# A change to a kernel

A Trainium2 kernel in Tile. Each change is traced through the code before it is run; then its result is given, and at the end why.

## The inputs

From the reference program:

~~~python
D_MODEL = 1024
BATCH = 1
SEQ = 512
DEPTH = 2
DEC_BATCH = 1
DEC_SEQ = 1024
PAST_LEN = 128
HEAD_DIM = 64
GRID_W = 64
A_HEADS = 8
A_KV_HEADS = 2
A_ROPE_THETA = 10000.0
A_Q_BLOCK = 128
B_HEADS = 8
B_PATTERNS = ((128, 1), (512, 4), (2048, 16))
B_ROPE_THETA = 500000.0
B_ROPE_DIMS = HEAD_DIM // 4
B_Q_BLOCK = 64
C_HEADS = 12
C_WIN_H = 8
C_WIN_W = 16
D_GROUPS = 4
D_GROUP_DIM = 64
A_WIDTH = A_HEADS * HEAD_DIM
A_KV_WIDTH = A_KV_HEADS * HEAD_DIM
B_WIDTH = B_HEADS * HEAD_DIM
C_WIDTH = C_HEADS * HEAD_DIM
D_WIDTH = D_GROUPS * D_GROUP_DIM
AB_SPLITS = (A_WIDTH, A_KV_WIDTH, A_KV_WIDTH, A_WIDTH, B_WIDTH, B_WIDTH, B_WIDTH, B_WIDTH)
AB_IN = sum(AB_SPLITS)
AB_OUT = A_WIDTH + B_WIDTH
CD_SPLITS = (C_WIDTH, C_WIDTH, C_WIDTH, C_WIDTH, D_WIDTH, D_WIDTH)
CD_IN = sum(CD_SPLITS)
CD_OUT = C_WIDTH + D_WIDTH
N_EVEN = (DEPTH + 1) // 2
N_ODD = DEPTH // 2
EPS = 1e-6
NEG_INF = -1e30
kernel_name = 'hybrid_bidir_encoder_two_groups'
_drawn_inputs = setup_inputs
def setup_inputs(seed: int = 0) -> dict:
    key = jax.random.key(seed)
    ks = jax.random.split(key, 16)
    f32 = jnp.float32
    d = D_MODEL
    return {
        'x_prompt': jax.random.normal(ks[0], (BATCH, SEQ, d), f32),
        'x_sample': jax.random.normal(ks[1], (DEC_BATCH, DEC_SEQ, d), f32),
        'c_prompt': jax.random.normal(ks[2], (BATCH, d), f32),
        'c_sample': jax.random.normal(ks[3], (DEC_BATCH, d), f32),
        'pre_g': 1.0 + 0.1 * jax.random.normal(ks[4], (DEPTH, d), f32),
        'post_g': 1.0 + 0.1 * jax.random.normal(ks[5], (DEPTH, d), f32),
        'ada_w': 0.3 * d ** -0.5 * jax.random.normal(ks[6], (DEPTH, d, 3 * d), f32),
        'ada_b': 0.01 * jax.random.normal(ks[7], (DEPTH, 3 * d), f32),
        'w_in_ab': d ** -0.5 * jax.random.normal(ks[8], (N_EVEN, d, AB_IN), f32),
        'w_out_ab': AB_OUT ** -0.5 * jax.random.normal(ks[9], (N_EVEN, AB_OUT, d), f32),
        'qn_a': 1.0 + 0.1 * jax.random.normal(ks[10], (N_EVEN, HEAD_DIM), f32),
        'kn_a': 1.0 + 0.1 * jax.random.normal(ks[11], (N_EVEN, HEAD_DIM), f32),
        'w_in_cd': d ** -0.5 * jax.random.normal(ks[12], (N_ODD, d, CD_IN), f32),
        'w_out_cd': CD_OUT ** -0.5 * jax.random.normal(ks[13], (N_ODD, CD_OUT, d), f32),
        'rpb_c': 0.1 * jax.random.normal(ks[14], (N_ODD, C_HEADS, 2 * C_WIN_H - 1, 2 * C_WIN_W - 1), f32),
        'lin_d': D_WIDTH ** -0.5 * jax.random.normal(ks[15], (N_ODD, D_WIDTH, D_WIDTH), f32),
    }
def setup_inputs(seed=0):
    import zlib
    import numpy as np
    out = dict(_drawn_inputs(seed))
    spreads = {}
    factors = {'ada_b': 3.288, 'qn_a': 8.0, 'kn_a': 8.0, 'rpb_c': 8.0}
    for name, (base, spread) in spreads.items():
        noise = np.random.default_rng([zlib.crc32(name.encode()), seed]).standard_normal(out[name].shape)
        drawn = base * np.exp(spread * noise) if base else spread * noise
        out[name] = __import__('jax').numpy.asarray(drawn.astype(out[name].dtype))
    for name, factor in factors.items():
        out[name] = (out[name] * factor).astype(out[name].dtype)
    return out
~~~

## The kernel

This version passes the check below. Parts that the changes do not touch are left out, as marked.

~~~python
from contextlib import ExitStack
import numpy as np
import concourse.bass as bass
import concourse.tile as tile
from concourse import mybir
from concourse._compat import with_exitstack
from concourse.masks import make_identity
F32 = mybir.dt.float32
F32R = mybir.dt.float32r
AF = mybir.ActivationFunctionType
ALU = mybir.AluOpType
AX = mybir.AxisListType
PSUM = bass.MemoryType.PSUM
DRAM = bass.MemoryType.DRAM
P = 128
D = 1024
KC = D // P
HD = 64
EPS = 1e-6
# ... lines 20 to 28 stand in the diff
class Group:
    def __init__(self, name, idx, S, u0):
        self.name, self.idx, self.S = name, idx, S
        self.NT = S // P
        self.U = S // 512
        self.u0 = u0
        self.n = S // 4
        self.hf = self.n // P
        self.rows = S // GRID
        self.nhalf = self.rows // 8
def groups():
    return [Group("s", 1, 1024, 0), Group("p", 0, 512, 2)]
def rope(pos, dim, theta):
    inv = (np.float32(theta) ** (-np.arange(0, dim, 2, dtype=np.float32) / np.float32(dim))).astype(np.float32)
    ang = pos.astype(np.float32)[:, None] * inv[None, :]
    return np.cos(ang).astype(np.float32), np.sin(ang).astype(np.float32)
def constants():
    c = {}
    for g in groups():
        S = g.S
        p = np.arange(S)
        t = 4 * (P * (p // 512) + p % P) + p % 512 // P
        cr, sr = rope(t // GRID, HD // 2, 10000.0)
        cc, sc = rope(t % GRID, HD // 2, 10000.0)
        cb, sb = rope(t, HD // 4, 500000.0)
        tab = np.concatenate([cr, cr, cc, cc, -sr, sr, -sc, sc, cb, cb, -sb, sb], 1)
        c["rope_" + g.name] = tab.reshape(g.NT, P, 160).transpose(1, 0, 2)
        H = S // 2
        k = np.arange(S)
        norm = 0.5 / np.sqrt(S * 64.0)
        cs = np.cos(2 * np.pi * ((np.arange(H)[:, None] * k[None, :]) % S) / S) * norm
        sn = -np.sin(2 * np.pi * ((np.arange(H)[:, None] * k[None, :]) % S) / S) * norm
        sn[0] = np.cos(np.pi * k) * norm
        b = np.arange(S).reshape(S // 512, 8, 4, 16).transpose(0, 2, 1, 3).reshape(-1)
        c["dft_" + g.name] = np.concatenate([cs, sn], 0)[:, b]
# ... lines 64 to 71 left out
    with np.errstate(divide="ignore"):
        cls = np.where(cnt > 0, np.log(np.maximum(cnt, 1e-9)), BIG)
    c["mask_b"] = np.concatenate([F0, J1, J0, J1, J0, L1, cls], 1)
    rr, jj = np.arange(P) // 16, np.arange(P) % 16
    mc = []
    for h in range(2):
        r0 = np.clip(8 * h + rr - 4, 0, 8)[:, None]
        kr = 4 * h + np.arange(12)[None, :]
        mc.append(np.where((kr >= r0) & (kr < r0 + 8), 0.0, BIG))
    for i in (0, 1, 3):
        c0 = np.clip(16 * i + jj - 8, 0, GRID - 16)[:, None]
        kc = 16 * i - 8 + np.arange(32)[None, :]
        mc.append(np.where((kc >= c0) & (kc < c0 + 16), 0.0, BIG))
    c["mask_c"] = np.concatenate(mc, 1)
    q = np.arange(64)
    ang = 2 * np.pi * ((q[:, None] * q[None, :]) % 64) / 64
    bd = np.zeros((2, P, P))
    for s in (0, 64):
        bd[0, s:s + 64, s:s + 64] = np.cos(ang)
        bd[1, s:s + 64, s:s + 64] = np.sin(ang)
    c["chan"] = bd.transpose(1, 0, 2)
    return {k: np.ascontiguousarray(v.astype(np.float32)) for k, v in c.items()}
class Body:
    def __init__(self, ctx, tc, aps, outs, dbg=None):
        self.ctx, self.tc, self.nc = ctx, tc, tc.nc
        self.a, self.o = aps, outs
        self.G = groups()
# ... lines 99 to 104 stand in the diff
    def mm(self, out, l, r, start, stop):
        self.nc.tensor.matmul(out, l, r, start=start, stop=stop, skip_group_check=True)
    def tr(self, out, in_):
        k = in_.shape[0]
        self.nc.tensor.transpose(out, in_, self.ident[:k, :k])
    def rsqrt(self, pool, ss, scale, w, name):
        nc = self.nc
        t = pool.tile([P, w], F32, tag="rs_t", name=name + "t", bufs=3)
        nc.vector.tensor_scalar(t, ss, scale, EPS, op0=ALU.mult, op1=ALU.add)
        r = pool.tile([P, w], F32, tag="rs_r", name=name + "r", bufs=4)
        nc.gpsimd.tensor_tensor(r, t, self.mhalf[:, :w], op=ALU.pow)
        return r
    def setup(self):
        nc, tc, ctx = self.nc, self.tc, self.ctx
        self.cp = cp = ctx.enter_context(tc.tile_pool(name="const", bufs=1))
        self.ps = ps = ctx.enter_context(tc.tile_pool(name="ps", bufs=2, space=PSUM))
        self.dr = dr = ctx.enter_context(tc.tile_pool(name="dr", bufs=1, space=DRAM))
        self.ident = cp.tile([P, P], F32, name="ident")
        make_identity(nc, self.ident)
        self.mhalf = cp.tile([P, 8], F32, name="mhalf")
        nc.vector.memset(self.mhalf, -0.5)
# ... lines 126 to 133 stand in the diff
        nc.vector.scalar_tensor_tensor(t2, th, 1.0, cT, op0=ALU.add, op1=ALU.mult)
        self.sc = cp.tile([P, KC, 32], F32, name="sc")
        nc.vector.memset(self.sc, 0.0)
        nc.vector.tensor_scalar_mul(self.sc[:, :, 0:2], t2.rearrange("p g j -> p j g"), 0.5)
        self.sel = cp.tile([P, 2], F32, name="sel")
        nc.vector.tensor_add(self.sel, self.ident[:, 0:2], self.ident[:, 32:34])
        nc.vector.tensor_add(self.sel, self.sel, self.ident[:, 64:66])
        nc.vector.tensor_add(self.sel, self.sel, self.ident[:, 96:98])
        self.adb = cp.tile([P, 2, 3, KC], F32, name="adb")
        self.x1 = {}
        for g in self.G:
            for h in range(g.hf):
                self.x1[g.name, h] = dr.tile([512, D], F32, name=f"x1_{g.name}{h}")
        self.modd = [dr.tile([2, D], F32, name=f"mod{l}") for l in range(2)]
        self.mod = cp.tile([P, 2, 2, KC, 2], F32, name="mod")
    def pD(self, name):
        return self.ps.tile([P, 512], F32, tag="D", name=name, bufs=DB)
# ... lines 151 to 156 left out
    def adaln(self, l, c, tag="x", slots=XB):
        nc, pool = self.nc, self.sb
        o = c * 512
        row, col = o // D, o % D
        aw = self.a["ada_w"][l].rearrange("(p j) e -> p j e", p=P)
        ps = self.pD(f"ada{l}{c}")
        for j in range(0, KC, 2):
            wt = pool.tile([P, 2, 512], F32, tag=tag, name=f"aw{l}{c}{j}", bufs=slots)
            self.dma(wt, aw[:, j:j + 2, o:o + 512])
            for k in range(2):
                q = 32 * ((j + k) % 4)
                self.nc.tensor.matmul(ps[q:q + 32, :], self.sc[:, j + k, :], wt[:, k], start=(j < 4), stop=(j >= 4),
                                      tile_position=(0, q), skip_group_check=True)
        parts = pool.tile([P, 2, 512], F32, tag="sp", name=f"mod{l}{c}", bufs=SPB)
        nc.scalar.copy(parts[:, 0], ps)
        if row == 2:
            mt = parts[0:2, 1]
            b = pool.tile([2, 2, 512], F32, tag="sp", name=f"mob{l}{c}", bufs=SPB)
            self.dma(b[:, 0], self.a["ada_b"][l:l + 1, o:o + 512].to_broadcast([2, 512]))
            self.dma(b[:, 1], self.a["post_g"][l:l + 1, col:col + 512].to_broadcast([2, 512]))
            po = self.pD(f"adg{l}{c}")[0:2]
            self.mm(po, self.sel, parts[:, 0], True, True)
            nc.vector.tensor_add(mt, po, b[:, 0])
            nc.vector.tensor_mul(mt, mt, b[:, 1])
            self.dma(self.modd[l][:, col:col + 512], mt)
            return
        pt = self.pD(f"adt{l}{c}")[:, 0:8].rearrange("p (k g) -> p k g", g=2)
        for k in range(4):
            self.mm(pt[:, k], parts[:, 0, k * P:(k + 1) * P], self.sel, True, True)
        ks = slice(4 * (c % 2), 4 * (c % 2) + 4)
        mod = self.mod[:, l, row, ks, :]
        nc.vector.tensor_add(mod, pt, self.adb[:, l, row, ks].unsqueeze(2).to_broadcast([P, 4, 2]))
        if row == 1:
            nc.vector.scalar_tensor_tensor(mod, mod, 1.0, self.adb[:, l, 2, ks].unsqueeze(2).to_broadcast([P, 4, 2]),
                                           op0=ALU.add, op1=ALU.mult)
    def gate_row(self, l, g, nm):
        t = self.sb.tile([P, D], F32, tag="row", name="row" + nm, bufs=RB)
        self.dma(t, self.modd[l][g.idx:g.idx + 1, :].to_broadcast([P, D]))
# ... lines 195 to 203 left out
    def operand(self, nm, c):
        return (self.sb.tile([P, 2, 512], F32R, tag="hh", name=f"hh{nm}{c}", bufs=HB),
                self.sb.tile([P, 2, 512], F32R, tag="hl", name=f"hl{nm}{c}", bufs=HB))
    def s1_norm(self, l, u, ys=None):
# ... lines 208 to 210 left out
        for j in range(4):
            i = 4 * gu + j
            nm = f"{l}{u}{j}"
            if ys:
                x = ys[j]
            else:
                x = pool.tile([P, D], F32, tag="x", name="x" + nm, bufs=XB)
# ... lines 218 to 224 left out
            r = self.rsqrt(pool, s1, 1.0 / D, 1, "r" + nm)
            nc.vector.tensor_scalar_mul(x, x, r)
            xs.append(x)
# ... lines 228 to 233 left out
    def s1_part(self, l, u, xs, H, n, pts={}, classes=False, alloc=None):
        nc = self.nc
        g, _ = self.unit_of[u]
        for c in range(len(H[0]), len(H[0]) + n):
            hh, hl = self.operand(f"{l}{u}", c)
            for e in range(2):
# ... lines 240 to 246 left out
                if e == 0:
                    nc.scalar.activation(tv, pt, AF.Identity, scale=scale, bias=shift)
                    nc.vector.tensor_copy(hh[:, e], t)
                    nc.vector.tensor_sub(hl[:, e], t, hh[:, e])
                else:
                    nc.vector.tensor_scalar(tv, pt, scale, shift, op0=ALU.mult, op1=ALU.add)
                    nc.scalar.copy(hh[:, e], t)
                    nc.gpsimd.tensor_sub(hl[:, e], t, hh[:, e])
            H[0].append(hh)
            H[1].append(hl)
    def s1(self, l, u):
        H = [], []
        self.s1_part(l, u, self.s1_norm(l, u), H, 4)
        return H
    def s1_steps(self, l, u, ys=None):
        H, xs = ([], []), self.s1_norm(l, u, ys)
        return H, lambda n: self.s1_part(l, u, xs, H, n, classes=ys is not None, alloc=(self.pT, self.pS))
    def w_pair(self, shape, name):
        self.wn += 1
        if self.wx and self.wn % (WB + WX) >= WB:
            pool, tag, bufs = self.wx, "wx", WX
        else:
            pool, tag, bufs = self.sb, "w", WB
        return [pool.tile(shape, F32R, tag=tag + x, name=f"w{x}{name}", bufs=bufs) for x in "hl"]
    def load_w(self, src, name, dve=()):
        nc, pool = self.nc, self.sb
        nc_ = src.shape[1]
        v = src.rearrange("(k p) c -> p k c", p=P)
        his, los = [], []
        for c in range(KC // 2):
            st = pool.tile([P, 2, nc_], F32, tag="ws", name=f"ws{name}{c}", bufs=WSB)
            self.dma(st, v[:, 2 * c:2 * c + 2, :])
            hi, lo = self.w_pair([P, 2, nc_], f"{name}{c}")
            nc.scalar.copy(hi, st)
            (nc.vector if c in dve else nc.gpsimd).tensor_sub(lo, st, hi)
            his.append(hi)
            los.append(lo)
        return his, los
# ... lines 285 to 291 stand in the diff
            rh, rl = his[k // 2][:, k % 2, :], los[k // 2][:, k % 2, :]
            self.mm(ps[:, t], lh, rh, n == 0, False)
            self.mm(ps[:, t], lh, rl, False, False)
            self.mm(ps[:, t], ll, rh, False, k == KC - 1)
    def chan_gemm(self, ps, H, w, c, blocks=False):
        hh, hl = H
        his, los = w
        o = ps.rearrange("p (i r j) -> p i r j", r=8, i=4) if blocks else ps
        for k in range(KC):
            lh, ll = (t[k // 2][:, k % 2, c * P:(c + 1) * P] for t in (his, los))
            rh, rl = (t[k // 2][:, k % 2, :] for t in (hh, hl))
            if blocks:
                rh, rl = (t.rearrange("p (r i j) -> p i r j", r=8, i=4) for t in (rh, rl))
            self.mm(o, lh, rh, k == 0, False)
            self.mm(o, lh, rl, False, False)
            self.mm(o, ll, rh, False, k == KC - 1)
    def spill_hl(self, ps, dst, u, scale, nm, classes=False):
        nc = self.nc
        st = self.sb.tile([P, 2, 512], F32R, tag="sp", name="sp" + nm, bufs=SPB)
# ... lines 311 to 322 left out
    def spill_v(self, ps, nh, dsts, nm):
        nc = self.nc
        st = self.sb.tile([P, 2, nh, P], F32R, tag="sp", name="vst" + nm, bufs=SPB)
# ... lines 326 to 332 left out
    def spill_v1(self, ps, nm):
        st = self.sb.tile([P, 2, 512], F32, tag="sp", name="vst" + nm, bufs=SPB)[:, :, 0:256]
        self.nc.scalar.mul(st, ps, 0.5)
        return st
    def spill_gate(self, ps, dst, nm):
        nc = self.nc
        st = self.sb.tile([P, 2, 512], F32, tag="sp", name="gt" + nm, bufs=SPB)
# ... lines 340 to 342 left out
    def qk_a(self, ps, nh, tab, dst, nm):
        nc, pool = self.nc, self.l0
# ... lines 345 to 362 left out
    def qk_b(self, ps, nh, tab, dst, nm):
        nc, pool = self.nc, self.l0
# ... lines 365 to 373 left out
    def scratch0(self):
        dr = self.dr
        self.qd, self.kd, self.vd, self.gd, self.md = {}, {}, {}, {}, {}
        for g in self.G:
            n = g.name
            for p in range(8):
                self.qd[0, n, p] = dr.tile([2, P, g.S], F32R, name=f"q0{n}{p}")
            for p in [0, 4, 5, 6, 7]:
                self.kd[0, n, p] = dr.tile([2, P, g.S], F32R, name=f"k0{n}{p}")
            self.vd[0, n, "a"] = dr.tile([g.S, 2, P], F32R, name=f"va0{n}")
            for q in range(2):
                self.vd[0, n, q] = dr.tile([g.S, 256], F32, name=f"vb0{n}{q}")
            for l in range(2):
                for u in range(g.U):
                    for k in range(KC):
# ... lines 389 to 399 stand in the diff
            self.rope_b(g)
        if kind == "kva":
            self.rope_a(g, 1)
        elif kind == "qa0":
            self.rope_a(g, 0)
        for u in us:
            self.s2_0_unit(Hs[u], u, w, typ, q, f"{kind}{u}")
    def s2_0_unit(self, H, u, w, typ, q, nm):
        pool = self.l0
        g, gu = self.unit_of[u]
        n = g.name
        if typ in ("ga", "gb"):
            for c in range(2):
                ps = self.pD(f"g{nm}{c}")
                self.chan_gemm(ps, H, w, c)
                self.flush()
                p = 2 * q + c + (4 if typ == "gb" else 0)
# ... lines 417 to 419 left out
        for jp in range(2):
            i = 4 * gu + 2 * jp
            ps = self.pD(f"t{nm}{jp}").rearrange("p (t c) -> p t c", t=2)
            self.tok_gemm(ps, H, w, jp)
            if jp == FLUSH:
                self.flush()
            if typ == "vb":
                dst = self.vd[0, n, q].rearrange("(r a) d -> r a d", r=4)[2 * jp:2 * jp + 2, P * gu:P * gu + P]
                self.dma(dst.rearrange("t p d -> p t d"), self.spill_v1(ps, f"{nm}{jp}"))
                continue
            js = slice(i, i + 2)
            t = pool.tile([P, 2, 256], F32, tag="qt", name=f"qt{nm}{jp}", bufs=QTB)
            toks.append(t)
            if typ == "kva":
                dst = self.vd[0, n, "a"][i * P:(i + 2) * P].rearrange("(t p) h d -> p t h d", t=2)
                self.spill_v(ps[:, :, 128:256], 2, [(dst, slice(0, 2))], f"{nm}{jp}")
                self.qk_a(ps[:, :, 0:128], 2, self.tab[:, js], t[:, :, 0:128], f"{nm}{jp}")
            elif typ == "qa":
                self.qk_a(ps, 4, self.tab[:, js], t, f"{nm}{jp}")
            else:
                self.qk_b(ps, 4, self.tabb[:, js], t, f"{nm}{jp}")
        if typ == "vb":
            return
        def finish():
            for c in range(1 if typ == "kva" else 2):
                pt = self.pD(f"qT{nm}{c}")
                for j in range(4):
                    o = pt[:, j * P:(j + 1) * P]
                    if typ == "qb":
                        o = pt.rearrange("p (t r a) -> p r t a", t=4, r=4)[:, j]
                    self.tr(o, toks[j // 2][:, j % 2, c * P:(c + 1) * P])
                if typ == "kva":
                    self.spill_hl(pt, self.kd[0, n, 0], gu, 1.0, nm)
                elif typ == "kb":
                    self.spill_hl(pt, self.kd[0, n, 4 + 2 * q + c], gu, 1.0, f"{nm}{c}", g.U > 1)
                else:
                    self.spill_hl(pt, self.qd[0, n, 2 * q + c + (4 if typ == "qb" else 0)], gu, 0.125, f"{nm}{c}")
        self.late.append(finish)
# ... lines 458 to 461 left out
    def rope_a(self, g, w):
        nc = self.nc
        t = self.l0.tile([P, g.NT, P], F32, name=f"rope{g.name}{w}", tag="rope", bufs=1)
# ... lines 465 to 473 left out
    def rope_b(self, g):
        self.tabb = self.l0.tile([P, g.NT, 32], F32, name=f"ropeb{g.name}", tag="ropeb", bufs=1)
        self.dma(self.tabb, self.a["rope_" + g.name][:, :, P:160])
    def load_q(self, src, row, u, name, twice=False):
        q = []
        for i, x in enumerate("hl"):
            t = self.sb.tile([P, 512], F32R, tag="q" + x, name=f"q{x}{name}", bufs=QB)
# ... lines 481 to 486 left out
            q.append(t)
        return q
    def load_k(self, src, row, S, name):
        k = self.sb.tile([P, S], F32R, tag="k", name="k" + name, bufs=KB)
        self.dma(k, src[:, row:row + HD, :])
        return k
# ... lines 493 to 495 left out
    def split_pt(self, pt, nm, w=512, rows=P):
        nc, pool = self.nc, self.sb
        h = pool.tile([P, 512], F32R, tag="pth", name="pth" + nm, bufs=PTB)
        nc.scalar.copy(h[:rows, :w], pt[:rows, :w])
        lo = pool.tile([P, 512], F32R, tag="ptl", name="ptl" + nm, bufs=PTB)
# ... lines 501 to 505 left out
    def copy_pt(self, pt, nm, w=512, rows=P):
        self.np += 1
        t = self.sb.tile([P, 512], F32, tag="pt" + "hl"[self.np % 2], name="ptc" + nm, bufs=PTB)
        (self.nc.vector.tensor_copy if self.np % PTD == 0 else self.nc.scalar.copy)(t[:rows, :w], pt[:rows, :w])
# ... lines 510 to 513 left out
    def fold(self, po, nm, w=512, view=None):
        nc = self.nc
        of = self.sb.tile([P, 512], F32, tag="ofin", name="of" + nm, bufs=FB)
# ... lines 517 to 522 left out
    def attn_a(self, g, kv):
# ... lines 524 to 526 left out
        km = self.load_k(self.kd[0, n, 0], HD * kv, S, f"a{n}{kv}")
        Vs = []
        for c in range(nh):
            V = pool.tile([P, 4, P], F32R, tag="V", name=f"Va{n}{kv}{c}", bufs=VB)
            self.dma(V, self.vd[0, n, "a"][512 * c:512 * c + 512, kv, :].rearrange("(t p) d -> p t d", p=P))
            Vs.append(V)
        for head in range(4 * kv, 4 * kv + 4):
            pr, hh = head // 2, head % 2
            for qp in range(NT // 2):
                if qp % 2 == 0:
                    q = self.load_q(self.qd[0, n, pr], HD * hh, qp // 2, f"a{n}{head}{qp}")
                nm = f"a{n}{head}{qp}"
                es = []
                for t in range(2):
# ... lines 541 to 543 left out
                    for c in range(nh):
                        ps = self.pS(f"s{nm}{t}{c}")
                        cs = slice(512 * c, 512 * c + 512)
                        self.qk(ps, q, slice(qi * P, (qi + 1) * P), km[:, cs])
                        nc.vector.tensor_reduce(mx[:, c:c + 1], ps, op=ALU.max, axis=AX.X, negate=True)
                        pss.append(ps)
# ... lines 550 to 553 left out
                    e = pool.tile([P, 1024], F32, tag="e", name=f"e{nm}{t}", bufs=EB)
# ... lines 555 to 565 left out
                    es.append(e)
# ... lines 567 to 579 left out
                self.dma(self.md[0, n, pr][HD * hh:HD * hh + HD, qp * 256:(qp + 1) * 256], of)
# ... lines 581 to 583 left out
    def load_vb(self, g, h, pr, nm):
        pool, n, nn = self.sb, g.name, g.n
        vsrc = self.vd[0, n, (pr - 4) // 2][:, P * (pr % 2):P * (pr % 2) + P]
        V1 = pool.tile([P, 5, P], F32, tag="V", name="V1" + nm, bufs=VB)
# ... lines 588 to 598 left out
        for c in range(g.U):
            V = pool.tile([P, 4, P], F32, tag="V", name=f"V2{nm}{c}", bufs=VB)
            self.dma(V, vsrc[512 * c:512 * c + 512].rearrange("(t p) d -> p t d", p=P))
            V2.append(V)
        return [V1], V2
    def attn_b_unit(self, g, h, head):
        nc, pool = self.nc, self.sb
        n, S, NT, nn, hf = g.name, g.S, g.NT, g.n, g.hf
        pr, hh = 4 + head // 2, head % 2
        nm = f"b{n}{head}{h}"
        km = self.load_k(self.kd[0, n, pr], HD * hh, S, nm)
        qh, ql = self.load_q(self.qd[0, n, pr], HD * hh, h, nm, True)
        qf = pool.tile([P, 512], F32, tag="qf", name="qf" + nm, bufs=1)
        nc.gpsimd.tensor_add(qf, qh, ql)
        kf, ql = km.bitcast(F32), ql[0:HD]
        if hh == 0:
            self.vt = self.load_vb(g, h, pr, nm)
        V1, V2 = [[t[:, i, HD * hh:HD * hh + HD] for t in ts for i in range(t.shape[1])] for ts in self.vt]
        k4 = km.rearrange("p (r a) -> p r a", r=4)
        es = [pool.tile([P, 1024], F32, tag="e", name=f"e{nm}{i}", bufs=EB) for i in range(2)]
        ev = []
        for t in range(4):
# ... lines 621 to 639 left out
            if nn == 256:
                m = self.mb[:, bo:bo + 256]
# ... lines 642 to 645 left out
            else:
                for x, (c0, c1, mo) in enumerate(((0, 256, bo), (256, 256 + nn, co))):
                    nc.vector.tensor_tensor_reduce(out=e[:, c0:c1], in0=ps[:, c0:c1], in1=self.mb[:, mo:mo + c1 - c0],
# ... lines 649 to 658 left out
            ev.append(e)
        po = self.pO(f"o{nm}")
        for gi in range(2):
            pt = self.pT(f"pt1{nm}{gi}")
            for i, (t, j) in enumerate(((0, 0), (0, 1), (1, 0), (1, 1))):
# ... lines 664 to 677 left out
        self.dma(self.md[0, n, pr][HD * hh:HD * hh + HD, 512 * h:512 * h + 512], of)
    def s3_operand(self, l, u):
        nc, pool = self.nc, self.sb
        g, gu = self.unit_of[u]
        n = g.name
        us = slice(gu * 512, gu * 512 + 512)
        ops = []
        for k in range(KC):
            if k % 2 == 0:
                ops.append(self.operand(f"m{l}{u}", k // 2))
            hh, hl = (t[:, k % 2] for t in ops[-1])
            st = pool.tile([P, 2, 512], F32, tag="sp", name=f"og{l}{u}{k}", bufs=SPB)
            self.dma(st[:, 0], self.md[l, n, k][:, us])
            self.dma(st[:, 1], self.gd[l, n, gu, k])
            t = st[:, 0]
            (nc.vector if k % 2 else nc.gpsimd).tensor_mul(t, t, st[:, 1])
            nc.scalar.copy(hh, t)
            nc.vector.tensor_sub(hl, t, hh)
        return [[o[i] for o in ops] for i in range(2)]
    def s3(self, l, u, tag="x", H=None, step=None, last=None):
        nc, pool = self.nc, self.sb
        g, gu = self.unit_of[u]
        n = g.name
        H = H or self.s3_operand(l, u)
        G = self.gate_row(l, g, f"g{l}{u}")
        ys = [pool.tile([P, D], F32, tag=tag, name=f"y{l}{u}{j}", bufs=XB if tag == "x" else EB) for j in range(4)]
        ss = [pool.tile([P, 4], F32, tag="yss", name=f"yss{l}{u}{j}", bufs=4) for j in range(4)]
        for job in range(4):
            c = slice(256 * job, 256 * job + 256)
            w = self.load_w(self.a["w_out_ab" if l == 0 else "w_out_cd"][0][:, c], f"o{l}{u}{job}", W3)
            for jp in range(2):
                ps = self.pD(f"y{l}{u}{job}{jp}").rearrange("p (t c) -> p t c", t=2)
                self.tok_gemm(ps, H, w, jp)
                for t in range(2):
                    j = 2 * jp + t
                    sq = pool.tile([P, 512], F32, tag="scr", name=f"ysq{l}{u}{job}{j}", bufs=SCB)
                    nc.scalar.activation(sq[:, 0:256], ps[:, t], AF.Square, accum_out=ss[j][:, job:job + 1])
                    nc.vector.tensor_mul(ys[j][:, c], ps[:, t], G[:, c])
            if step:
                step()
        r = last and last()
        for j in range(4):
            i = 4 * gu + j
            nm = f"{l}{u}{j}"
            xt, xb = ("sp", SPB) if (l, u) in XSP else ("x", XB)
            x = pool.tile([P, D], F32, tag=xt, name="xo" + nm, bufs=xb)
            if l == 0:
                self.dma(x, self.x_src(0, g, i))
            else:
                self.dma(x, self.blocks_of(self.x1[n, gu], g, j))
            s1 = pool.tile([P, 1], F32, tag="ys1", name="ys1" + nm, bufs=2)
            nc.vector.tensor_reduce(s1, ss[j], op=ALU.add, axis=AX.X)
            rs = self.rsqrt(pool, s1, 1.0 / D, 1, "yr" + nm)
            x, xr = ys[j], x
            nc.vector.scalar_tensor_tensor(x, x, rs, xr, op0=ALU.mult, op1=ALU.add)
            if l == 0:
                self.dma(self.x1[n, gu].rearrange("(a r) d -> r a d", r=4)[j], x)
            else:
                self.dma(self.blocks_of(self.o["y_sample" if g.idx else "y_prompt"][0], g, i), x)
        return ys, r
    def scratch1(self):
        dr = self.dr
        self.ut = {}
        for g in self.G:
            n = g.name
            for p in range(6):
                self.qd[1, n, p] = dr.tile([2, P, g.S], F32R, name=f"q1{n}{p}")
                self.kd[1, n, p] = dr.tile([2, P, g.S], F32R, name=f"k1{n}{p}")
            for q in range(3):
# ... lines 747 to 758 stand in the diff
        g, gu = self.unit_of[u]
        n = g.name
        if typ == "v":
            for jp in range(2):
                gr = 2 * gu + jp
                ps = self.pD(f"t{nm}{jp}").rearrange("p (t c) -> p t c", t=2)
                self.tok_gemm(ps, H, w, jp)
                st = self.spill_v1(ps, f"{nm}{jp}").rearrange("p t (h d) -> p t h d", h=2)
                for t in range(2):
                    self.dma(self.vd[1, n, q][:, 2 * t:2 * t + 2, :, gr, :].rearrange("h r c d -> (r c) h d"), st[:, t])
            return
        for c in range(2):
            ps = self.pD(f"c{nm}{c}")
            self.chan_gemm(ps, H, w, c, typ in "qgd")
            if typ == "q":
                self.spill_hl(ps, self.qd[1, n, 2 * q + c], gu, 1.0, f"{nm}{c}")
            elif typ == "k":
                self.spill_hl(ps, self.kd[1, n, 2 * q + c], gu, 1.0, f"{nm}{c}")
            elif typ in "gd":
                self.spill_gate(ps, self.gd[1, n, gu, 2 * q + c + (6 if typ == "d" else 0)], f"{nm}{c}")
            else:
                if gu == 0:
                    self.ut[n, c] = pool.tile([P, g.S], F32, name=f"u{n}{c}", tag="x", bufs=XB)
# ... lines 782 to 789 left out
                     t[:, :, 15 - j:15 - j + 32])
    def attn_c(self, g, h, quad):
        for head in range(4 * quad, 4 * quad + 4):
            self.attn_c_unit(g, h, head)
    def attn_c_unit(self, g, h, head):
        nc, pool = self.nc, self.sb
        n, S, nh = g.name, g.S, g.nhalf
        nrow = 12 if nh == 2 else 8
        NG = nrow // 4
        pr, hh = head // 2, head % 2
        nm = f"c{n}{head}{h}"
        T = self.l1.tile([P, nrow, 32], F32, tag="bt", name="T" + nm, bufs=2)
        r0 = 1 + 4 * h if nh == 2 else 5
        src = self.bias_dr[:, head, r0:r0 + nrow, :]
# ... lines 804 to 810 stand in the diff
            self.vt = []
            for i in range(4):
                c0, c1 = max(16 * i - 8, 0), min(16 * i + 24, GRID)
                V = pool.tile([P, NG, P], F32, tag="V", name=f"V{nm}{i}", bufs=VB)
                self.dma(V[0:4 * (c1 - c0)], vsrc[:, c0:c1, h:h + NG].rearrange("r c g d -> r c (g d)"))
                self.vt.append(V)
        Vs = [V[:, :, HD * hh:HD * hh + HD] for V in self.vt]
        if nh == 2:
            TT = self.l1.tile([P, nrow, 32], F32, tag="btr", name="TT" + nm, bufs=1)
            nc.gpsimd.tensor_add(TT, T, self.mrow[:, h, :].unsqueeze(2).to_broadcast([P, nrow, 32]))
            T = TT
        bias = {}
        for kind, wo, w in ((0, 8, 24), (1, 0, 32), (2, 0, 24)):
            b = self.l1.tile([P, nrow, w], F32, tag="bias", name=f"bi{nm}{kind}", bufs=BB)
            nc.gpsimd.tensor_add(b, T[:, :, wo:wo + w], self.mcol[:, kind, wo:wo + w].unsqueeze(1).to_broadcast([P, nrow, w]))
            bias[kind] = b
        po = self.pO("o" + nm)
        k3 = km.rearrange("p (r c) -> p r c", c=GRID)
        for i in range(4):
            c0, c1 = max(16 * i - 8, 0), min(16 * i + 24, GRID)
            w = c1 - c0
            W, kw = nrow * w, 4 * w
            b = bias[(0, 1, 1, 2)[i]]
            e = pool.tile([P, 1024], F32, tag="e", name=f"e{nm}{i}", bufs=EB)[:, 0:W]
            ps = self.pS(f"s{nm}{i}")[:, 0:W]
            self.qk(ps.rearrange("p (r c) -> p r c", c=w), q, slice(P * i, P * i + P), k3[:, :, c0:c1])
# ... lines 837 to 852 left out
        self.dma(self.md[1, n, pr][HD * hh:HD * hh + HD, 512 * h:512 * h + 512], self.fold(po, nm))
    def lin_fold(self, nm):
# ... lines 855 to 863 left out
        ln = pool.tile([P, 2, 512], F32, name="lin" + nm, tag="sp", bufs=SPB)
# ... lines 865 to 878 left out
    def fourier(self, g):
        nc, pool = self.nc, self.sb
        n, S = g.name, g.S
        H = S // 2
# ... lines 883 to 885 left out
        for c in range(2):
            u = self.ut[n, c]
            f = pool.tile([P, S], F32, name=f"f{n}{c}", tag="x", bufs=XB)
            rev = u[:, H + 1:S][:, ::-1]
            nc.vector.tensor_add(f[:, 1:H], u[:, 1:H], rev)
            nc.vector.tensor_sub(f[:, H + 1:S], u[:, 1:H], rev)
            nc.vector.tensor_copy(f[:, 0:1], u[:, 0:1])
            nc.vector.tensor_copy(f[:, H:H + 1], u[:, H:H + 1])
            fs.append(f)
        def second():
            ah, al = [], []
            for c in range(KT // 4):
                if g is self.gp:
                    th, tl = (x.rearrange("p a (b e) -> p (a b) e", e=256) for x in self.operand("f" + n, c))
                else:
                    th, tl = (pool.tile([P, 4, 256], F32R, tag="e", name=f"f{x}{n}{c}", bufs=EB) for x in "hl")
                ah += [th[:, t] for t in range(4)]
                al += [tl[:, t] for t in range(4)]
            for t in range(KT):
                cs = 0 if t < KT // 2 else 1
                ps = (self.pT if g is self.gs else self.pD)(f"a{n}{t}")[:, 0:256]
                s = slice(t * P, (t + 1) * P)
                uhl = pool.tile([P, 4, 2, P], F32R, tag="sp", name=f"uh{n}{t}", bufs=SPB)
# ... lines 909 to 921 left out
                if t == KT // 2:
                    pm = (self.pT if g is self.gs else self.pD)(f"am{n}")[0:2, 0:256]
# ... lines 924 to 927 left out
        def third(ah, al):
            for h in range(S // 512):
                hs = slice(512 * h, 512 * h + 512)
                po = [self.pD(f"od{n}{h}{e}") for e in range(2)]
                for t in range(KT):
                    st = pool.tile([P, 512], F32, tag="ws", name=f"ds{n}{h}{t}", bufs=WSB)
# ... lines 934 to 938 left out
                        es = slice(e * P, (e + 1) * P)
                        self.mm(po[e], ah[t][:, es], ch, t == 0, False)
                        self.mm(po[e], ah[t][:, es], cl, False, False)
                        self.mm(po[e], al[t][:, es], ch, False, t == KT - 1)
                for e in range(2):
                    m = pool.tile([P, 2, 512], F32, tag="sp", name=f"dm{n}{h}{e}", bufs=SPB)
                    nc.scalar.copy(m[:, 0], po[e])
                    self.dma(self.md[1, n, 6 + e][:, hs], m[:, 0])
        return second, third
    def run(self):
        self.setup()
        tc = self.tc
        self.sb = sb = self.ctx.enter_context(tc.tile_pool(name="sb", bufs=1))
# ... lines 952 to 974 stand in the diff
            for g, us in ((gp, [2]), (gs, [0, 1])):
                done = []
                if g is gs:
                    done = jobs[3:3 + LEAD0 + LEAD1]
                    for kind in done[:LEAD0]:
                        self.s2_0_job(Hs, [0], kind)
                    self.bias_shift()
                    self.s3(0, 2, "e")
                    Hs[1], step = self.s1_steps(0, 1)
                    for kind, i in zip(done[LEAD0:], ST0):
                        step(i[0])
                        self.s2_0_job(Hs, [0], kind)
                        step(i[1])
                for kind in jobs:
# ... lines 989 to 996 stand in the diff
                    elif kind == "vb0":
                        self.attn_b(g, 0, 0)
                    elif kind == "vb1":
                        self.attn_b(g, 0, 1)
                        if g is gs:
                            self.attn_b(g, 1, 0)
                            self.attn_b(g, 1, 1)
        with tc.tile_pool(name="l1", bufs=1) as self.l1:
            mk = self.l1.tile([P, 120], F32, name="mkc", tag="mkc", bufs=1)
            self.dma(mk, self.a["mask_c"])
            self.mrow = mk[:, 0:24].rearrange("p (h r) -> p h r", h=2)
            self.mcol = mk[:, 24:120].rearrange("p (k w) -> p k w", w=32)
            jobs = ["u0"] + [t + str(q) for q in range(3) for t in "kqv"] + ["g0", "g1", "g2", "d0"]
            Hs = {2: self.s1(1, 2)}
            for n, kind in enumerate(jobs):
                self.s2_1_job(Hs, [2], kind)
                if n == 0:
                    second, third = self.fourier(gp)
                if n == FP[0]:
# ... lines 1016 to 1029 stand in the diff
            Hs[1], step = self.s1_steps(1, 1, ys)
            for kind, i in zip(jobs[LEADA:lead], ST2):
                step(i[0])
# ... lines 1033 to 1039 stand in the diff
                    four = second()
                if n == FS[1]:
                    third(*four)
                    for q in range(3):
                        self.attn_c(gp, 0, q)
                elif kind[0] == "v":
                    self.attn_c(gs, 0, int(kind[1]))
# ... lines 1047 to 1053 stand in the diff
def trunk_kernel(ctx, tc, aps, outs, dbg=None):
    Body(ctx, tc, aps, outs, dbg).run()
def layout(inputs):
    f = {k: np.ascontiguousarray(np.asarray(v)) for k, v in inputs.items()}
    rpb = f.pop("rpb_c")[0]
# ... lines 1059 to 1064 stand in the diff
def kernel(**inputs):
    import concourse.bacc as bacc
    from concourse.bass_utils import run_bass_kernel_spmd
    arrays = layout(inputs)
    nc = bacc.Bacc("TRN2", target_bir_lowering=False, num_devices=1)
    aps = {k: nc.dram_tensor(k, v.shape, mybir.dt.from_np(v.dtype), kind="ExternalInput").ap()
           for k, v in arrays.items()}
    outs = {k: nc.dram_tensor(k, s, F32, kind="ExternalOutput").ap() for k, s in OUTS.items()}
    with tile.TileContext(nc, schedule_with_timeline_sim=True) as tc:
        trunk_kernel(tc, aps, outs)
    r = run_bass_kernel_spmd(nc, [arrays], core_ids=[0])
    return r.results[0]["y_prompt"], r.results[0]["y_sample"]
~~~

## The check

Each version is built for the chip and then run in the instruction-level simulator with its race detector on. The run must end, and the outputs must be finite and agree with the reference within bounds. A version can fail by a data race, a semaphore race, a deadlock, NaN or inf, wrong values, a read of memory that it has not written, or a refusal by the build. The simulator fills memory that was never written with NaN and refuses most reads of bytes that still belong to an earlier tile. Tile gives a tile its slot at its first write; tiles of one tag take their slots in the order in which the code first writes them, while other ready work may be reordered; a deadlock over slots is found when the kernel is built.

## Change 1, to the kernel above

~~~diff
--- before.py
+++ after.py
@@ -20,9 +20,13 @@
 BIG = -1.0e30
 GRID = 64
 NCH = 12
-XB, HB, WB, WSB, SPB, QB, KB, VB, EB, PTB, FB, BB, PTD = 5, 8, 4, 4, 3, 2, 1, 5, 4, 2, 2, 4, 3
+XB, HB, WB, WSB, SPB, QB, KB, VB, EB, PTB, FB, BB, PTD = 5, 8, 4, 4, 3, 2, 1, 5, 4, 2, 2, 4, 2
 DB, TB, OB, SB, QTB, FLUSH, QT2, RB, SCB, LEAD, LEAD0, LEAD1, N30, WX = 3, 2, 1, 2, 3, 1, 1, 1, 2, 2, 4, 3, 13, 2
 FP, FS = (0, 1), (0, 1)
+N30P = 13
+CK = 1
+PRE, KOUT = (("kva",), ()), 2
+MODW = []
 LEADA, XSP = 0, ((0, 0), (1, 0), (1, 1), (1, 2))
 ST0, ST1, ST2 = ((0, 0), (0, 2), (0, 2)), (0, 2, 2, 0, 0, 0, 0, 0, 0), ((0, 2), (0, 2))
 W0, W1, W3 = (), (1, 3), (1, 3)
@@ -99,6 +103,7 @@
         self.gs, self.gp = self.G
         self.unit_of = [(self.gs, 0), (self.gs, 1), (self.gp, 0)]
         self.wn, self.wx, self.rope_of, self.np = 0, None, None, 0
+        self.pre, self.outer = {}, KOUT
     def dma(self, dst, src):
         dst, src = (t.bitcast(F32) if t.dtype == F32R else t for t in (dst, src))
         self.nc.sync.dma_start(dst, src)
@@ -126,8 +131,7 @@
         self.scratch0()
         self.scratch1()
         cT = cp.tile([P, 2, KC], F32, name="cT")
-        for g, nm in ((0, "c_prompt"), (1, "c_sample")):
-            self.dma(cT[:, g, :], self.a[nm].rearrange("o (p j) -> p (o j)", p=P))
+        self.dma(cT, self.a["c"])
         th = cp.tile([P, 2, KC], F32, name="cth")
         nc.scalar.activation(th, cT, AF.Tanh, scale=0.5)
         t2 = cp.tile([P, 2, KC], F32, name="ct2")
@@ -285,7 +289,8 @@
     def tok_gemm(self, ps, H, w, jp):
         hh, hl = H
         his, los = w
-        steps = [(t, k) for t in range(2) for k in range(KC)] if jp == 0 else [(t, k) for k in range(KC) for t in range(2)]
+        outer, self.outer = jp == 1 or self.outer > 0, self.outer - 1
+        steps = [(t, k) for k in range(KC) for t in range(2)] if outer else [(t, k) for t in range(2) for k in range(KC)]
         for n, (t, k) in enumerate(steps):
             js = slice((2 * jp + t) * P, (2 * jp + t + 1) * P)
             lh, ll = (x[k // 2][:, k % 2, js] for x in (hh, hl))
@@ -389,11 +394,13 @@
                         self.gd[l, n, u, k] = dr.tile([P, 512], F32, name=f"g{l}{n}{u}{k}")
                 for k in range(KC):
                     self.md[l, n, k] = dr.tile([P, g.S], F32, name=f"m{l}{n}{k}")
+    def w_0(self, kind, u):
+        base = dict(qa=0, kv=512, ga=768, qb=1280, kb=1792, vb=2304, gb=2816)
+        c0 = base[kind[:2]] + (0 if kind == "kva" else 256 * int(kind[2]))
+        return self.load_w(self.a["w_in_ab"][0][:, c0:c0 + 256], f"{kind}{u}", W0)
     def s2_0_job(self, Hs, us, kind):
-        base = dict(qa=0, kva=512, ga=768, qb=1280, kb=1792, vb=2304, gb=2816)
         typ, q = (kind, 0) if kind == "kva" else (kind[:2], int(kind[2]))
-        c0 = base[typ] + 256 * q
-        w = self.load_w(self.a["w_in_ab"][0][:, c0:c0 + 256], f"{kind}{us[0]}", W0)
+        w = self.pre.pop(kind, None) or self.w_0(kind, us[0])
         g = self.unit_of[us[0]][0]
         if g is not self.rope_of:
             self.rope_of = g
@@ -747,12 +754,14 @@
                 self.vd[1, n, q] = dr.tile([2, 4, GRID, g.rows // 4, P], F32, name=f"v1{n}{q}")
         self.Gd = [[dr.tile([P, 2, 256], F32R, name=f"G{x}{cs}") for x in "hl"] for cs in range(2)]
         self.bias_dr = dr.tile([16, NCH, 24, 32], F32, name="bias_dr")
-    def s2_1_job(self, Hs, us, kind):
+    def s2_1_job(self, Hs, us, kind, mid=None):
         base = dict(q=0, k=768, v=1536, g=2304, u=3072, d=3328)
         typ, q = kind[0], int(kind[1])
         c0 = base[typ] + 256 * q
         w = self.load_w(self.a["w_in_cd"][0][:, c0:c0 + 256], f"1{kind}{us[0]}", W1)
-        for u in us:
+        for i, u in enumerate(us):
+            if i == 1 and mid:
+                mid()
             self.s2_1_unit(Hs[u], u, w, typ, q, f"1{kind}{u}")
     def s2_1_unit(self, H, u, w, typ, q, nm):
         nc, pool = self.nc, self.sb
@@ -804,7 +813,12 @@
         self.dma(T, bass.AP(src.tensor, src.offset, [[32, 8], [NCH * 24 * 32, 16], [1, 32 * nrow]]))
         T = T[:, ::-1, :]
         K0 = 4 * h * GRID
-        km = self.load_k(self.kd[1, n, pr][:, :, K0:K0 + nrow * GRID], HD * hh, nrow * GRID, nm)
+        ksrc = self.kd[1, n, pr][:, :, K0:K0 + nrow * GRID]
+        if hh and CK:
+            km = self.l1.tile([P, nrow * GRID], F32R, tag="kc", name="k" + nm, bufs=1)
+            self.dma(km, ksrc[:, HD:P])
+        else:
+            km = self.load_k(ksrc, HD * hh, nrow * GRID, nm)
         q = self.load_q(self.qd[1, n, pr], HD * hh, h, nm)
         if hh == 0:
             vsrc = self.vd[1, n, head // 4][pr % 2]
@@ -952,23 +966,22 @@
         gs, gp = self.gs, self.gp
         with tc.tile_pool(name="l0", bufs=1) as self.l0:
             H = [], []
-            for l in range(2):
-                self.dma(self.adb[:, l, 0:2].rearrange("p r k -> p (r k)"),
-                         self.a["ada_b"][l, 0:2 * D].rearrange("(m p) -> p m", p=P))
-                self.dma(self.adb[:, l, 2], self.a["pre_g"][l].rearrange("(k p) -> p k", p=P))
+            self.dma(self.adb, self.a["mod_b"])
             self.adaln(0, 2, "hl", HB)
             xs = self.s1_norm(0, 2)
             self.adaln(0, 0, "hl", HB)
+            for kind in PRE[0]:
+                self.pre[kind] = self.w_0(kind, 2)
             self.adaln(0, 3, "hh", HB)
+            for kind in PRE[1]:
+                self.pre[kind] = self.w_0(kind, 2)
             self.adaln(0, 1, "e", EB)
             pts = {k: self.s1_transpose(0, 2, xs, k, f) for k, f in enumerate([self.pS] * SB + [self.pT] * TB + [self.pO] * OB)}
             self.s1_part(0, 2, xs, H, 4, pts)
             self.qn = self.l0.tile([P, 2, HD], F32, name="qn", tag="qn", bufs=1)
             self.dma(self.qn[:, 0, :], self.a["qn_a"].to_broadcast([P, HD]))
             self.dma(self.qn[:, 1, :], self.a["kn_a"].to_broadcast([P, HD]))
-            self.mb = self.l0.tile([P, 1248], F32, name="mask_b", tag="mask", bufs=1)
-            self.dma(self.mb, self.a["mask_b"])
-            mods = [(0, 4), (0, 5)] + [(1, c) for c in range(6)]
+            mods = [(0, 4), (0, 5)] + MODW + [(1, c) for c in range(6)]
             self.late = []
             jobs = ["kva", "qa0", "qa1", "kb0", "qb0", "vb0", "kb1", "qb1", "vb1", "ga0", "ga1", "gb0", "gb1"]
             Hs = {2: H}
@@ -989,8 +1002,12 @@
                     if g is gp and kind == "ga0":
                         Hs[0] = self.s1(0, 0)
                     self.s2_0_job(Hs, [1] if kind in done else us, kind)
-                    if mods:
-                        self.adaln(*mods.pop(0))
+                    m = mods.pop(0) if mods else None
+                    if m:
+                        self.adaln(*m)
+                    if g is gp and kind == "qa1":
+                        self.mb = self.l0.tile([P, 1248], F32, name="mask_b", tag="mask", bufs=1)
+                        self.dma(self.mb, self.a["mask_b"])
                     if kind == "kb0":
                         self.attn_a(g, 0)
                         self.attn_a(g, 1)
@@ -1016,14 +1033,16 @@
                     four = second()
                 if n == FP[1]:
                     third(*four)
+                if n == N30P:
+                    H0 = self.s3_operand(0, 0)
                 if n == N30:
-                    ys, H = self.s3(0, 0, last=(lambda: self.s3_operand(0, 1)) if n == len(jobs) - 1 else None)
+                    ys, H = self.s3(0, 0, H=H0, last=(lambda: self.s3_operand(0, 1)) if n == len(jobs) - 1 else None)
                     Hs[0], step = self.s1_steps(1, 0, ys)
                     st = iter(ST1)
                 elif n > N30:
                     step(next(st))
             self.wx = self.l1
-            lead = LEAD
+            lead, ops = LEAD, []
             for kind in jobs[:LEADA]:
                 self.s2_1_job(Hs, [0], kind)
             ys, _ = self.s3(0, 1, "e", H, lambda: step(next(st)))
@@ -1033,7 +1052,8 @@
                 self.s2_1_job(Hs, [0], kind)
                 step(i[1])
             for n, kind in enumerate(jobs):
-                self.s2_1_job(Hs, [1] if kind in jobs[:lead] else [0, 1], kind)
+                mid = (lambda: ops.append(self.s3_operand(1, 2))) if n == len(jobs) - 1 else None
+                self.s2_1_job(Hs, [1] if kind in jobs[:lead] else [0, 1], kind, mid)
                 if n == 0:
                     second, third = self.fourier(gs)
                 if n == FS[0]:
@@ -1047,7 +1067,7 @@
                     if kind == "v2":
                         for q in range(3):
                             self.attn_c(gs, 1, q)
-            H = self.s3_operand(1, 2)
+            H = ops[0]
             for u in (2, 0, 1):
                 _, H = self.s3(1, u, H=H, last=(lambda: self.s3_operand(1, (u + 1) % 3)) if u != 1 else None)
 @with_exitstack
@@ -1059,6 +1079,9 @@
     pad = np.zeros((NCH, 24, 48), rpb.dtype)
     pad[:, 4:19, 8:39] = rpb
     f["rpb_pad"] = np.ascontiguousarray(pad[:, ::-1])
+    f["c"] = np.ascontiguousarray(np.stack([f.pop("c_prompt")[0], f.pop("c_sample")[0]]).reshape(2, P, KC).transpose(1, 0, 2))
+    b = np.concatenate([f["ada_b"][:, :2 * D].reshape(2, 2, KC, P), f.pop("pre_g").reshape(2, 1, KC, P)], 1)
+    f["mod_b"] = np.ascontiguousarray(b.transpose(3, 0, 1, 2))
     f.update(constants())
     return f
 OUTS = {"y_prompt": (1, 512, D), "y_sample": (1, 1024, D)}
~~~

### Trace

1. The diff in order.
 - Constants: `PTD` 3 to 2; new `N30P = 13`, `CK = 1`, `PRE, KOUT = (("kva",), ()), 2`, `MODW = []`.
 - `__init__`: `self.pre = {}`, `self.outer = 2`.
 - `setup`: two loads of `cT` become one from `a["c"]`.
 - `tok_gemm`: the loop nest depends on a counter.
 - `w_0` split out of `s2_0_job`; tags `ws`, `wh`, `wl`.
 - `s2_1_job`: callback `mid` between units.
 - `attn_c_unit`: odd heads load K into new tag `kc` in pool `l1`.
 - `run`: `adb` in one DMA from `mod_b`; `kva` weights loaded early; `mask_b` loaded after `qa1`; `s3_operand(0, 0)` called outside `s3`; `s3_operand(1, 2)` moved into the last job.
 - `layout`: builds `c` and `mod_b`, pops `c_prompt`, `c_sample`, `pre_g`.

2. Is `c` laid out as `cT` expects? The removed load put element `p*8 + j` of row g at `cT[p, g, j]`. The new array stacks prompt, then sample, giving (2, 1024), reshapes to (2, 128, 8) and transposes by (1, 0, 2) to (128, 2, 8). Entry [p, g, j] is row g, element `8p + j`. Order g=0 prompt, g=1 sample agrees with `Group.idx`. It closes on `.reshape(2, P, KC).transpose(1, 0, 2)`.

3. Is `mod_b` equal to the three former loads? `ada_b[:, :2D]` reshapes to (l, row, k, p), element `row*1024 + k*128 + p`; the old pattern `"(m p) -> p m"` with m = 8*row + k reads the same. `pre_g` as (2, 1, 8, 128) becomes row 2. Concatenation gives (2, 3, 8, 128), and `transpose(3, 0, 1, 2)` gives (128, 2, 3, 8), the shape of `adb`. All 48 columns are written, before the first `adaln` reader at (0, 0). `ada_b` itself stays in `f` for the gate row. The printed readers of `pre_g`, `c_prompt` and `c_sample` are exactly the removed lines. The values are right.

4. `tok_gemm`. `outer, self.outer = jp == 1 or self.outer > 0, self.outer - 1` parses as a pair. Calls 1 and 2 are `kva` unit 2, jp = 0 and 1; only jp = 0 changes nest, and from call 3 the rule is the old one. Could interleaving the two halves of a bank lose a partial sum? Steps are (0,0), (1,0), (0,1), (1,1), ..., (1,7). Start is set only for `n == 0`, on columns 0..255. The Trainium skill's PSUM page says that start clears the whole bank's bits in the written quadrants, and a later matmul without it overwrites where clear. Step (1,0) on columns 256..511 thus overwrites, its next two products add, and no second start occurs. One start on the first matmul of the bank is the idiom that page gives. It closes on `n == 0`.

5. Early weights. `w_0("kva", 2)`: `kind[:2]` is "kv", base 512, offset 0, so c0 = 512. For `qa1` c0 = 256; `kb1` 2048; `gb1` 3072. All match the old bases. The call takes all four `wh` and four `wl` slots (WB = 4). Does anything before the `kva` job need a `w` slot? `adaln(0, 3, "hh", HB)`, `adaln(0, 1, "e", EB)` and `s1_part` use `hh`, `hl`, `e`, `sp` and PSUM tags in the printed lines, never `w`. The `ws` tiles are freed by the copy and the subtraction. No cycle. `self.pre.pop(kind, None)` empties the entry, so the gs `kva` job reloads. `wn` counts the same four pairs first, and `wx` is None there.

6. `mask_b`. Read by `attn_b`, first reached at gp `vb0`. Jobs run kva, qa0, qa1, kb0, qb0, vb0; the load comes after `qa1` with `g is gp`. gp is the first group, so gs reads the same live tile. `m = mods.pop(0) if mods else None` keeps the old sequence, as `MODW` is empty.

7. `copy_pt`. With PTD = 2, an even `np` goes to VectorE and also picks tag `pth`; odd goes to ScalarE and `ptl`. Both engines may read PSUM and write fp32 SBUF. Only the engine changes; Tile orders the tiles' accesses.

8. Tag `kc`. `ksrc` is (2, 128, nrow*64); `ksrc[:, HD:P]` is (2, 64, W). `load_k` with row = HD moved `src[:, 64:128, :]`, the same bytes, to a tile of the same [P, W] shape and F32R type. `self.dma` bitcasts both to F32. With bufs=1 the next odd head waits for the last `qk` of the former one, which waits on nothing later. Names `k` + nm are unique. `attn_c` runs only inside `l1`.

9. Space. `kc` adds 768*4 = 3072 bytes. Printed `sb` tags: x 20480, hh 32768, hl 32768, w 16384, ws 8192, sp 12288, q 8192, k 4096, V 12800, e 16384, pth/ptl 8192, ofin 4096, qf 2048, row 4096, scr 4096: 186880. `const` is 2216. `l1`: mkc 480, bt 3072, btr 1536, bias 6144, wx 8192, kc 3072: 22496. Together 211592, against about 208 KiB from the Trainium skill's SBUF page. That leaves about 1,200 bytes, less small statistics tiles. Tiles of `l1` in omitted lines (around `lin_fold`, `fourier`) could break this; the deciding lines are left out. The printed sum fits, so this stays a real risk, not a finding.

10. `N30P`. `jobs` has 1 + 9 + 3 + 1 = 14 entries, last index 13. N30P = N30 = 13, so `H0` is made immediately before `s3`, and `H = H or ...` keeps it. The old call also formed the operand before the gate row. Nothing moves.

11. `mid` in the last job. At n = 13, `d0`, us = [0, 1] as lead covers only the first two jobs. Slots: `Hs[0]` holds 4 hh and 4 hl, `Hs[1]` the other 4 and 4, of 8 each. After unit 0, `s3_operand(1, 2)` needs 4 and 4. `Hs[0]`'s last reader is unit 0's `chan_gemm`, already written and independent of what follows, so the slots come free. Unit 1 reads `Hs[1]`, untouched. `sp` rotates three slots: the gate tiles of unit 0 are drained by their stores, and each `og` tile by its multiply, copy and subtraction. No deadlock.

12. Are the DRAM inputs written by then? It reads `md[1, "p", 0..7]` and `gd[1, "p", 0, 0..7]`. `attn_c(gp, 0, q)` ran at n = FS[1] = 1 for pairs 0..5; gp's `third` at FP[1] = 1 of the gp loop wrote 6 and 7; gp jobs g0..g2 and d0 wrote the gates. All precede the call, and Tile tracks those tiles. `H = ops[0]` is filled once, and `s3(1, 2)` consumes it first. The following operand for unit 0 then takes `Hs[1]`'s slots after the last job.

13. Weighing: layouts, column offsets, accumulation flags and slot lifetimes all close. The riskiest new access is the early `s3_operand(1, 2)`, closed by `attn_c(gp, 0, q)` at n = 1 and by unit 0 being `Hs[0]`'s last reader. The residual doubt is SBUF room for `kc`, which would be a build refusal. The forecast is a pass.

Verdict before the run: it passes the check (chance of passing: 82 in 100).

### Result

The version passed the check.

## Why change 1 passed

A near version read memory that it had not written, or went out of bounds:

~~~text
RuntimeError: Attempt to read data for sbuf tensor adb_230 (id: 13) accessed memory that's uninitialized
~~~

From that version to this one:

~~~diff
--- before.py
+++ after.py
@@ -967,6 +967,6 @@
         with tc.tile_pool(name="l0", bufs=1) as self.l0:
             H = [], []
+            self.dma(self.adb, self.a["mod_b"])
             self.adaln(0, 2, "hl", HB)
-            self.dma(self.adb, self.a["mod_b"])
             xs = self.s1_norm(0, 2)
             self.adaln(0, 0, "hl", HB)
~~~

`adb` is most easily broken by position. Tile takes each read's dependency from the writes traced before it, so the load must precede the first reader in program order. That reader is the first modulation call, `self.adaln(0, 2, "hl", HB)`. For c = 2, `o` is 1024, so `row` is 1 and `col` is 0. It does not return early, and it adds `self.adb[:, l, row, ks]` and then multiplies by `self.adb[:, l, 2, ks]`, columns 0 to 3 of each.

In this version `self.dma(self.adb, self.a["mod_b"])` stands above that call and fills all 48 floats per partition (2 x 3 x 8). The transposed `mod_b` carries the same values as the four loads it replaced (two in each pass of the loop over `l`), so both position and contents hold.

The near version differs only in placing that one line after `self.adaln(0, 2, "hl", HB)`. The vector reads are then traced with no earlier writer, and the simulator reports `adb_230` as uninitialized. The message names the tensor but not the instruction; the likely first read is the `tensor_add` with `self.adb[:, l, row, ks]`. The deciding rule comes from the code's order and the stated check on unwritten memory. In the kernel before the change, the loop over `l` that loaded `adb` also stood above this call.

On a chip. No chip run of this version is shown, and a pass in the simulator leaves that open.

The trace in hindsight. The forecast was right. Step 3 decided the `adb` risk, checking values and position, but it is false in two places. It speaks of "three former loads", where two `self.dma` statements in a loop over two layers made four; the values are unaffected. It also says "before the first `adaln` reader at (0, 0)". The first reader is `adaln(0, 2)`, with row 1. By the step's own words, a load between the two calls would look safe, and that is the near version's failure. The 48 columns are right. Recounted, step 9's listed sizes do sum to 211592 bytes. The pass settles that the build finds room. Step 11's early `s3_operand(1, 2)` raised no slot deadlock. Step 12 named that operand's inputs correctly, and the run agrees.

To carry over. When several small loads are merged into one or moved, list the calls in program order, work out each call's indices, and confirm that the load precedes the first call that reads any part of the tile.
